# A change to a kernel

A Trainium2 kernel in Tile. Each change is traced through the code before it is run; then its result is given, and at the end why.

## The inputs

From the reference program:

~~~python
D_MODEL = 1024
BATCH = 1
SEQ = 1024
DEPTH = 2
CHUNK = 64
N_EVEN = (DEPTH + 1) // 2
N_ODD = DEPTH // 2
EPS = 1e-6
S5_WIDTH = D_MODEL
S5_GROUP = 16
S5_GROUPS = S5_WIDTH // S5_GROUP
S5_STATE = 64
RET_HEADS = 8
RET_DK = D_MODEL // (2 * RET_HEADS)
RET_DV = D_MODEL // RET_HEADS
RET_QK = RET_HEADS * RET_DK
RET_WIDTH = RET_HEADS * RET_DV
ROPE_BASE = 10000.0
AB_IN = 2 * S5_WIDTH + 2 * RET_QK + 2 * RET_WIDTH
AB_MIX = S5_WIDTH + RET_WIDTH
CONV_WIDTH = D_MODEL
CONV_K = 31
C_IN = 3 * CONV_WIDTH
kernel_name = 'hybrid_s5_retention_conformer_conv'
_drawn_inputs = setup_inputs
def setup_inputs(seed: int = 0) -> dict:
    key = jax.random.key(seed)
    ks = jax.random.split(key, 24)
    f32 = jnp.float32
    nrm = lambda k, shape, s: jax.random.normal(k, shape, f32) * s
    G, N, H = S5_GROUPS, S5_STATE, S5_GROUP
    a_re = -0.5 + nrm(ks[4], (N_EVEN, G, N), 0.01)
    a_im = math.pi * jnp.arange(N, dtype=f32)[None, None, :] + nrm(ks[5], (N_EVEN, G, N), 0.01)
    log_dt = jax.random.uniform(ks[6], (N_EVEN, G), f32, math.log(1e-3), math.log(1e-1))
    return {
        'x': nrm(ks[0], (BATCH, SEQ, D_MODEL), 1.0),
        'norm_g': 1.0 + nrm(ks[1], (DEPTH, D_MODEL), 0.01),
        'final_g': 1.0 + nrm(ks[2], (D_MODEL,), 0.01),
        'w_in_ab': nrm(ks[3], (N_EVEN, D_MODEL, AB_IN), D_MODEL ** -0.5),
        's5_a_re': a_re,
        's5_a_im': a_im,
        's5_log_dt': log_dt,
        's5_b_re': nrm(ks[7], (N_EVEN, G, N, H), (2.0 * H) ** -0.5),
        's5_b_im': nrm(ks[8], (N_EVEN, G, N, H), (2.0 * H) ** -0.5),
        's5_c_re': nrm(ks[9], (N_EVEN, G, H, N), (2.0 * N) ** -0.5),
        's5_c_im': nrm(ks[10], (N_EVEN, G, H, N), (2.0 * N) ** -0.5),
        's5_d': nrm(ks[11], (N_EVEN, S5_WIDTH), 1.0),
        's5_glu_w': nrm(ks[12], (N_EVEN, S5_WIDTH, S5_WIDTH), S5_WIDTH ** -0.5),
        's5_glu_b': nrm(ks[13], (N_EVEN, S5_WIDTH), 0.01),
        'w_out_ab': nrm(ks[14], (N_EVEN, AB_MIX, D_MODEL), AB_MIX ** -0.5),
        'w_in_c': nrm(ks[15], (N_ODD, D_MODEL, C_IN), D_MODEL ** -0.5),
        'conv_w': nrm(ks[16], (N_ODD, CONV_K, CONV_WIDTH), CONV_K ** -0.5),
        'conv_b': nrm(ks[17], (N_ODD, CONV_WIDTH), 0.01),
        'conv_ln_g': 1.0 + nrm(ks[18], (N_ODD, CONV_WIDTH), 0.01),
        'conv_ln_b': nrm(ks[19], (N_ODD, CONV_WIDTH), 0.01),
        'w_out_c': nrm(ks[20], (N_ODD, CONV_WIDTH, D_MODEL), CONV_WIDTH ** -0.5),
    }
def setup_inputs(seed=0):
    import zlib
    import numpy as np
    out = dict(_drawn_inputs(seed))
    spreads = {}
    factors = {'norm_g': 5.542,
     'final_g': 30.85,
     's5_a_re': 64.0,
     's5_a_im': 50.504,
     's5_log_dt': 51.168,
     's5_b_re': 64.0,
     's5_b_im': 64.0,
     's5_c_re': 64.0,
     's5_c_im': 64.0,
     's5_glu_b': 8.0,
     'conv_b': 8.0,
     'conv_ln_g': 49.534,
     'conv_ln_b': 47.93}
    for name, (base, spread) in spreads.items():
        noise = np.random.default_rng([zlib.crc32(name.encode()), seed]).standard_normal(out[name].shape)
        drawn = base * np.exp(spread * noise) if base else spread * noise
        out[name] = __import__('jax').numpy.asarray(drawn.astype(out[name].dtype))
    for name, factor in factors.items():
        out[name] = (out[name] * factor).astype(out[name].dtype)
    return out
~~~

## The kernel

This version passes the check below. Parts that the changes do not touch are left out, as marked.

~~~python
import math
from contextlib import ExitStack, nullcontext, contextmanager
from itertools import chain
import numpy as np
import concourse.bass as bass
import concourse.tile as tile
from concourse import mybir
from concourse.masks import make_identity
F32 = mybir.dt.float32
F32R = mybir.dt.float32r
I32 = mybir.dt.int32
AF = mybir.ActivationFunctionType
# ... lines 13 to 15 left out
P = 128
D = 1024
T = 1024
KB = 8
HALF = 512
NH = 8
EPS = 1e-6
CONV_K = 31
MAGIC = 12582912.0
N0, HOLD = 5, 1
# ... lines 26 to 33 stand in the diff
V_NG0, V_NG1, V_FG, V_GLUB, V_CB, V_LNG, V_LNB = range(7)
class Halves:
    def __init__(self, tiles):
        self.tiles = [t[:].rearrange("p (k n) -> p k n", k=KB // 2) for t in tiles]
    def __getitem__(self, i):
        p, kb, n = i
        return self.tiles[kb // (KB // 2)][p, kb % (KB // 2), n]
class Trunk:
    TAPS = (5, 5)
    def __init__(self, ctx, tc, A, out, dbg=None):
        self.ctx, self.tc, self.nc, self.A, self.out = ctx, tc, tc.nc, A, out
        self.dbg = dbg or {}
    def pool(self, name, bufs=1, space=None, stack=None, side=None):
        kw = {"space": space} if space is not None else {}
        if side is not None:
            kw["side"] = side
        if space is not DRAM:
# ... lines 51 to 54 left out
        return p.tile([P, HALF], F32, name=name, tag="aux" if aux else "mm")
    def vec(self, which, kb):
        return self.vecs[:, which * KB + kb: which * KB + kb + 1]
    def plan(self):
        A = self.A
# ... lines 60 to 66 stand in the diff
        seq += [((gate(i, 0), gate(i, 1)), f"{c}{i}") for i in range(8) for c in ("Sa", "Sb")]
        seq += [((gate(i, 0), gate(i, 1)), f"{c}{i}") for i in SWEEP2 for c in ("Sc", "Sd")]
        seq += [(A["w_glu"][nb], f"glu{nb}") for nb in range(8)]
        def wo(h):
            return [q for nb in range(8) for q in ((A["w_out"][nb], f"wos{nb}_{h}"),
                                                   (A["w_out"][8 + nb], f"wor{nb}_{h}"))]
        def ab(h):
            return [q for nb in range(8) for q in ((A["w_c"][8 + nb], f"cb{nb}_{h}"),
                                                   (A["w_c"][nb], f"ca{nb}_{h}"))]
        def cg(h, nbs):
            return [(A["w_c"][16 + nb], f"cg{nb}_{h}") for nb in nbs]
        seq += wo(0) + wo(1)[:4] + ab(0) + wo(1)[4:] + cg(0, range(G0)) + ab(1) + cg(0, range(G0, 8))
        seq += cg(1, range(G0))
        seq += [(A["w_out_c"][nb], f"woc{nb}_{h}") for h in range(2) for nb in range(8)]
        self.wseq, self.wissued, self.wgot = seq, {}, 0
        self.low_load, self.early_low = {}, None
        self.wnames, self.lo_d = {n for _, n in seq}, {}
        self.last_part = self.gp = None
    def wnext(self, name, ahead=2):
        assert self.wseq[self.wgot][1] == name, (self.wseq[self.wgot][1], name)
        for i in range(self.wgot, min(self.wgot + ahead + 1, len(self.wseq))):
            if i not in self.wissued:
                self.wissued[i] = self.wload(*self.wseq[i])
        self.wgot += 1
        return self.wissued.pop(self.wgot - 1)
# ... lines 92 to 95 left out
    def wload(self, src, name):
# ... lines 97 to 108 left out
    def wload_again(self, src, name, low):
        nc = self.nc
        wf = self.wp.tile([P, D], F32, name=f"wf_{name}", tag="wf", bufs=3)
        wh = self.wp.tile([P, KB, P], F32R, name=f"wh_{name}", tag="wh", bufs=3)
# ... lines 113 to 116 left out
            tiles = [self.op_tile(self.opA, "A1", f"wl{i}_{name}") for i in range(2)]
# ... lines 118 to 120 left out
        wl = self.wp.tile([P, KB, P], F32R, name=f"wl_{name}", tag="wl", bufs=3)
# ... lines 122 to 124 left out
    def wload_sums(self, src, name):
        nc = self.nc
        v, fl, A, B = nc.vector, "p k n -> p (k n)", slice(0, HALF), slice(HALF, D)
# ... lines 128 to 151 left out
        wh = self.wp.tile([P, KB, P], F32R, name=f"wh_{name}", tag="wh", bufs=3)
        wl = self.wp.tile([P, KB, P], F32R, name=f"wl_{name}", tag="wl", bufs=3)
# ... lines 154 to 158 left out
    def product(self, ps, w, half, x, start):
        wh, wl = w
# ... lines 161 to 166 left out
    def wload_pieces(self, src, name, pieces, lo):
        nc = self.nc
        wf = self.wp.tile([P, D], F32, name=f"wf_{name}", tag="wf", bufs=3)
        wh = self.wp.tile([P, KB, P], F32R, name=f"wh_{name}", tag="wh", bufs=3)
        wl = self.wp.tile([P, KB, P], F32R, name=f"wl_{name}", tag="wl", bufs=3)
# ... lines 172 to 180 left out
    def mm3(self, ps, w, kb, x, start, stop):
        nc = self.nc
        wh, wl = w
        xh, xl = x
        nc.tensor.matmul(ps, wh[:, kb, :], xh, start=start, stop=False)
        nc.tensor.matmul(ps, wh[:, kb, :], xl, start=False, stop=False)
        self.last_mm = nc.tensor.matmul(ps, wl[:, kb, :], xh, start=False, stop=stop)
    def gemm(self, ps, w, xs, hold=None):
        seq = [(w, xs, kb) for kb in range(KB)]
        self.gemm_seq(ps, seq, hold)
    def gemm_seq(self, ps, seq, hold=None):
        with ExitStack() as held:
            for i, (w, xs, kb) in enumerate(seq):
                if hold and i in hold:
                    held.enter_context(self.tc.issue_after(hold[i].ins))
                self.mm3(ps, w, kb, (xs[kb][0][:], xs[kb][1][:]), i == 0, i == len(seq) - 1)
    def op_tile(self, pool, tag, name):
        return pool.tile([P, HALF], F32R, name=name, tag=tag)
    def run(self):
        tc, nc, A = self.tc, self.nc, self.A
        self.ps_mm = self.pool("ps_mm", 3, PSUM)
        self.cp = self.pool("cp")
        self.wp = self.pool("wp")
        self.opA = self.pool("opA", 16)
        self.dram = self.pool("dram", 1, DRAM)
        self.ident = self.cp.tile([P, P], F32, name="ident")
        make_identity(nc, self.ident)
        self.ones = self.cp.tile([P, P], F32, name="ones")
        nc.vector.memset(self.ones[:], 1.0)
        self.ones_r = self.cp.tile([P, P], F32R, name="ones_r")
# ... lines 211 to 218 stand in the diff
        self.u_d = dt("u_d", [8, 8, 16, 8, P])
        self.y_d = dt("y_d", [8, 8, 16, 8, P])
        self.k_d = dt("k_d", [8, 112 + P, P])
        self.gs_d = dt("gs_d", [D, T])
        self.gr_d = dt("gr_d", [D, T])
        self.yn_d = dt("yn_d", [D, T])
        self.yr_d = dt("yr_d", [D, T])
# ... lines 226 to 232 stand in the diff
            with ExitStack() as st:
                self.layer0_front(st)
            with ExitStack() as st:
                self.retention(st)
        with ExitStack() as st:
            self.layer0_back_and_layer1(st)
    def layer0_front(self, st):
        tc, nc, A = self.tc, self.nc, self.A
# ... lines 241 to 244 left out
        xs = [[None] * KB for _ in range(2)]
        self.plan()
        ssum = ev.tile([P, T], F32, name="ssum")
        self.vecs = self.cp.tile([P, 7 * KB], F32, name="vecs")
        xt = {}
        def squares(kb):
# ... lines 251 to 254 left out
            sq = ev.tile([P, T], F32, name=f"sq_{kb}", tag="sq", bufs=2)
# ... lines 256 to 260 left out
        for _ in range(WARM):
            nc.tensor.matmul(idle[:, :P], self.ones[:], self.ones[:], start=True, stop=True)
        acc = [self.bank(f"ss{h}") for h in range(2)]
        for kb in range(KB):
# ... lines 265 to 272 left out
            for h in range(2):
# ... lines 274 to 284 left out
                xl_ins = nc.vector.scalar_tensor_tensor(xl[:], t[:, c], g, xh[:].bitcast(F32),
                                                        op0=ALU.mult, op1=ALU.subtract)
                xs[h][kb] = (xh, xl)
            if kb == KB - 2:
                split = xl_ins
# ... lines 290 to 292 left out
        self.xs = xs
# ... lines 294 to 309 left out
        for h in range(2):
            rp = acc[h]
# ... lines 312 to 315 left out
        def scaled(nb, w, name, cb):
            for h in range(2):
                ps = self.bank(f"mm_{name}_{h}", aux=False)
                self.gemm(ps[:], w, xs[h], {2: r_mm[h]} if nb == 2 else None)
                cb(h, ps)
        self.u_evac = {}
        def u_block(nb):
# ... lines 323 to 331 left out
            else:
                scaled(nb, self.wnext(f"u{nb}"), f"u{nb}", evac)
            nc.sync.dma_start(self.u_d[nb].rearrange("j h g m -> (h g) j m"), ut[:])
        def keys_queries(p):
            w, t = {}, {}
            for nm in "kq":
                w[nm] = self.wnext(f"{nm}{p}")
                t[nm] = uv.tile([P, T], F32, name=f"{nm}raw_{p}", tag="ut", bufs=2)
            for h in range(2):
                c = slice(h * HALF, (h + 1) * HALF)
                for nm in "kq":
                    ps = self.bank(f"mm_{nm}{p}_{h}", aux=False)
                    self.gemm(ps[:], w[nm], xs[h])
                    nc.vector.tensor_tensor(t[nm][:, c], ps[:], self.R[:, c], op=ALU.mult)
                yield
            for nm in "kq":
                nc.sync.dma_start(self.kq_d[nm][p * P:(p + 1) * P], t[nm][:])
        def values(s):
# ... lines 350 to 356 stand in the diff
                        kb = 2 * j + k
                        xh, xl = xs[h][kb]
                        nc.tensor.matmul(pss[b][:], xh[:, o], wh[:, k, :], start=kb == 0, stop=False)
                        nc.tensor.matmul(pss[b][:], xh[:, o], wl[:, k, :], start=False, stop=False)
                        nc.tensor.matmul(pss[b][:], xl[:, o], wh[:, k, :], start=False, stop=kb == KB - 1)
# ... lines 362 to 372 left out
        for nb in range(3):
# ... lines 374 to 384 left out
        for nb in range(5, 8):
# ... lines 386 to 388 left out
        xp = self.pool("xprep", 1, stack=st)
        sums = self.operand_sums(xp)
        for B in range(8):
            self.s5_states(B)
# ... lines 393 to 399 stand in the diff
            for _ in unit:
                pass
            for _ in range(2 * (B > 0)):
                next(sums, None)
            if B < 7:
# ... lines 405 to 425 stand in the diff
            nc.sync.dma_start(t[:], self.A["xT"][kb, :, c])
            v.scalar_tensor_tensor(t[:], t[:], self.vec(V_NG0, kb), self.R[:, c], op0=ALU.mult, op1=ALU.mult)
            return t
        for i in range(KB // 2):
            a0, a1 = load(i, 0), load(i, 1)
            t1 = xp.tile([P, HALF], F32, name=f"xt1_{i}", tag="f", bufs=5)
            v.tensor_tensor(t1[:], a1[:], a0[:], op=ALU.subtract)
            keep(t1, "t1", i)
            yield
            keep(a0, "a0", i)
            b1 = load(i + KB // 2, 1)
            keep(b1, "b1", i)
            yield
            v.tensor_tensor(a1[:], b1[:], a1[:], op=ALU.subtract)
            keep(a1, "t3", i)
            b0 = load(i + KB // 2, 0)
            keep(b0, "b0", i)
            yield
            v.tensor_tensor(a0[:], a1[:], a0[:], op=ALU.add)
            keep(a0, "t2", i)
# ... lines 446 to 460 stand in the diff
        return dst[k * P:(k + 1) * P]
    def gates_first(self, gp, i):
        nc, v, X = self.nc, self.nc.vector, self.X
        wa = self.wnext(f"Sa{i}")
        x = self.bank(f"mm_g{i}x", aux=False)
        self.product(x, wa, 0, X["a0"], True)
        s1 = gp.tile([P, HALF], F32, name=f"gp1_{i}", tag="p1", bufs=1)
        nc.scalar.copy(s1[:], x[:])
        wb = self.wnext(f"Sb{i}", ahead=1)
        z = self.bank(f"mm_g{i}z", aux=False)
        self.product(z, wb, 1, X["t2"], True)
        def part(q):
# ... lines 473 to 476 left out
            else:
                self.parts[i].append(t)
        part(0)
        self.wahead(2)
        self.product(x, wa, 1, X["b0"], False)
        t = gp.tile([P, HALF], F32, name=f"gc11_{i}", tag="gc", bufs=3)
        nc.scalar.copy(t[:], x[:])
        nc.sync.dma_start(self.gate_rows(i, 0)[:, :HALF], t[:])
        self.product(z, wb, 0, X["t1"], False)
# ... lines 486 to 492 left out
    def gates_second(self, gp, i):
        nc, v, X = self.nc, self.nc.vector, self.X
# ... lines 495 to 514 left out
    def square_sum(self, pool, t, nb, h, key, accs):
# ... lines 516 to 527 left out
        else:
            accs[(key, h)].append(sq[:])
    def chained(self, made, last=None):
        for ins in made:
            if last is not None:
# ... lines 533 to 541 left out
            yield
            self.tc.cur_priority = old
        return cm()
    def token_sums(self, terms):
        terms = [(ps[:, b * 64:(b + 1) * 64], a[:, b * P:(b + 1) * P]) for ps, a in terms
# ... lines 547 to 561 stand in the diff
        self.last_diag = self.nc.vector.tensor_tensor(
            dg, self.ident[:].unsqueeze(1).broadcast_to([P, nb, P]), r4.unsqueeze(2).broadcast_to([P, nb, P]), op=ALU.mult)
        self.last_spread = self.nc.tensor.matmul(ps, self.ones[:], dg.rearrange("p b t -> p (b t)"), start=True, stop=True)
    def rstd(self, parts, pool, name, idle=0):
        nc = self.nc
        n = parts[0].shape[1]
        nb = n // P
# ... lines 569 to 575 left out
        r4 = pool.tile([P, 4], F32, name=f"{name}_r4", tag="r4", bufs=2)[:, :nb]
        self.rsqrt(r4, ps[:, 0:64 * nb].rearrange("p (b x) -> p b x", x=64)[:, :, 0], 1.0 / D)
        rp = self.bank(f"{name}_R")
        with self.tc.issue_after(self.last_idle.ins) if idle else nullcontext():
            self.spread(rp[:, :n], r4, pool, name)
        return rp
    def s5_params(self, sp, tp):
        nc, A = self.nc, self.A
        v = nc.vector
        n_ = [0]
        NP = 32
        def t(shape=(NP,), dt=F32, keep=None):
            n_[0] += 1
            if keep:
                return sp.tile([P, *shape], dt, name=keep)
            return tp.tile([P, *shape], dt, name=f"s5t{n_[0]}", tag=f"s5t_{'x'.join(map(str, shape))}_{dt}",
                           bufs=4 if shape[0] in (3, 4, 8) else 8)
# ... lines 593 to 600 left out
        def load(name, shape, pool=sp):
# ... lines 602 to 653 left out
        q4 = t((2, NP))
# ... lines 655 to 684 left out
        def cmul(orr, oi, ar, ai, brr, bii, shape, eng=v):
            t1, t2, t3, t4 = t(shape), t(shape), t(shape), t(shape)
# ... lines 687 to 728 left out
        with self.tc.issue_after(self.last_phase.ins):
# ... lines 730 to 732 left out
            den, t2 = t(), t()
# ... lines 734 to 753 left out
        gp = nc.gpsimd
# ... lines 755 to 762 left out
    def outer(self, B, o_r, o_i, ar, ai, br, bi, view, op_r=ALU.subtract, op_i=ALU.add):
        gp = self.nc.gpsimd
        for o, op, (a0, b0), (a1, b1) in ((o_r, op_r, (ar, br), (ai, bi)), (o_i, op_i, (ar, bi), (ai, br))):
# ... lines 766 to 771 left out
        gp, v = nc.gpsimd, nc.vector
# ... lines 773 to 791 left out
    def s5_states(self, B):
        nc, w = self.nc, self.s5
        gp, v = nc.gpsimd, nc.vector
# ... lines 795 to 818 left out
        t2, t4 = (fl(self.big(f"m{i}_{B}", "tmpV", 4)) for i in range(2))
        v.tensor_tensor(t2, vi, ts, op=ALU.mult)
        v.tensor_tensor(t4, vr, ts, op=ALU.mult)
        v.tensor_tensor(vr, vr, tc, op=ALU.mult)
        v.tensor_tensor(vi, vi, tc, op=ALU.mult)
        v.tensor_tensor(vr, vr, t2, op=ALU.add)
        v.tensor_tensor(vi, vi, t4, op=ALU.subtract)
# ... lines 826 to 831 left out
        t2, t3 = (self.big(f"d{i}_{B}", "tmpV", 4) for i in range(2))
        v.tensor_tensor(c0(t2), c0(zi), c0(Ts), op=ALU.mult)
        v.tensor_tensor(c0(t3), c0(zr), c0(Ts), op=ALU.mult)
# ... lines 835 to 858 left out
    def s5_out(self, B):
# ... lines 860 to 876 left out
        for g2 in range(2):
            nc.scalar.copy(yb[:].rearrange("p (q g) m -> p q g m", g=2)[:, :, g2, :],
                           ps[g2][:].rearrange("p (q m) -> p q m", q=4))
        nc.sync.dma_start(self.y_d[B].rearrange("i h g m -> (i h) g m"), yb[:])
    def y_pass(self, rp, cb):
        nc = self.nc
        yt = rp.tile([P, 8, P], F32, name=f"yp_{cb}", tag="yp", bufs=1)
        nc.sync.dma_start(yt[:], self.y_d[cb].rearrange("i h g m -> (h g) i m"))
        yn = rp.tile([P, P, 8], F32, name=f"yn_{cb}", tag="ynt", bufs=1)
        nc.scalar.activation(yn[:], yt[:].rearrange("p i m -> p m i"), AF.Gelu_apprx_tanh)
        nc.sync.dma_start(self.yn_d[cb * P:(cb + 1) * P], yn[:].rearrange("p m i -> p (m i)"))
    def retention(self, st):
        nc, A = self.nc, self.A
        rp = self.rp = self.pool("ret", 1, stack=st)
        early = ExitStack()
        rq = self.rq = self.pool("retq", 1, stack=early, side="right")
        gp = self.gp = self.pool("gates", 1, stack=st)
# ... lines 894 to 897 left out
            f()
        self.rk = rq.tile([P, 2, T], F32, name="ropek")
        nc.sync.dma_start(self.rk[:], A["rope_k"])
        self.mask = rp.tile([P, NH, P], F32, name="retmask")
# ... lines 902 to 912 stand in the diff
            K, Q, qadds = self.ret_rotate(pair)
            V = self.ret_values(pair)
            for f in chunks[pair]:
                f()
            with ExitStack() as held:
                if pair:
                    held.enter_context(self.tc.issue_after(self.last_rs.ins))
                for cb in (2 * pair, 2 * pair + 1):
                    self.y_pass(rq, cb)
            def turned():
                if pair == 3:
                    early.close()
                    self.lp = self.pool("l1", side="right")
            self.ret_heads(pair, K, Q, qadds, V, turned)
        for f in chunks[4]:
# ... lines 928 to 935 stand in the diff
            raw = self.rq.tile([P, T], F32, name=f"{nm}raw_{pair}", tag="raw", bufs=2)
            nc.sync.dma_start(raw[:], src)
            swp = self.rq.tile([P, T], F32, name=f"{nm}swp_{pair}", tag="swp", bufs=2)
            o = rp.tile([P, T], F32, name=f"{nm}rot_{pair}", tag=f"{nm}rot", bufs=1)
            for b in range(4):
                s = b ^ 1
                nc.sync.dma_start(swp[32 * b:32 * b + 32, :], src[32 * s:32 * s + 32, :])
            for c in cs:
                nc.gpsimd.tensor_tensor(raw[:, c], raw[:, c], tab[:, 0, c], op=ALU.mult)
            for c in cs:
# ... lines 946 to 952 stand in the diff
    def ret_values(self, pair):
        vt = self.rp.tile([P, 8, 256], F32, name=f"v_{pair}", tag="v", bufs=1)
        self.nc.sync.dma_start(vt[:], self.v_d[:, pair * 256:(pair + 1) * 256].rearrange("(b p) n -> p b n", b=8))
        return lambda p, b, hh: vt[:, b, hh * P:(hh + 1) * P]
    def ret_heads(self, pair, K, Q, qadds, V, turned):
        nc, rp = self.nc, self.rp
        v = nc.vector
        kt = rp.tile([P, 8, P], F32, name=f"kt_{pair}", tag="kt", bufs=1)
        for hf in range(2):
            ps = self.bank(f"ktp{hf}_{pair}")
# ... lines 963 to 965 left out
            kd = self.kdec[:, 2 * pair:2 * pair + 2, :].rearrange("p h d -> p (h d)")
            self.last_kt = v.tensor_tensor(kt[:, 4 * hf:4 * hf + 4, :], ps[:].rearrange("p (b d) -> p b d", b=4),
                                           kd.unsqueeze(1).broadcast_to([P, 4, P]), op=ALU.mult)
        with self.tc.issue_after(self.last_kt.ins):
            for add in qadds:
                add()
        turned()
        S = rp.tile([P, 8, P], F32, name=f"S_{pair}", tag="S", bufs=1)
        for hf in range(2):
            ps = self.bank(f"kv{hf}_{pair}")
            for b4 in range(4):
# ... lines 977 to 979 left out
                for hh in range(2):
                    r = slice(64 * hh, 64 * hh + 64)
                    nc.tensor.matmul(ps[r, b4 * P:(b4 + 1) * P], kt[:, b, r], V(pair, b, hh),
# ... lines 983 to 995 left out
        for hf in range(2):
# ... lines 997 to 1002 left out
            for hh in range(2):
                self.masked[hf] = v.tensor_tensor(
                    sc[hh][:, 4 * hf:4 * hf + 4, :], sps[hh][:].rearrange("p (b i) -> p b i", b=4),
                    self.mask[:, 2 * pair + hh, :].unsqueeze(1).broadcast_to([P, 4, P]), op=ALU.mult)
        gts = []
        for hh in range(2):
            h = 2 * pair + hh
            gts.append(rp.tile([P, T], F32, name=f"grl_{h}", tag="grl", bufs=2))
        todo = []
        for hf in range(2):
            pss = [self.bank(f"ro{hf}_{2 * pair + hh}") for hh in range(2)]
            def products():
# ... lines 1015 to 1021 left out
                for hh in range(2):
                    for b4 in range(4):
                        b = 4 * hf + b4
                        yield nc.tensor.matmul(pss[hh][:, b4 * P:(b4 + 1) * P], sc[hh][:, b, :],
                                               V(pair, b, hh), start=False, stop=b4 == 3)
            last_ro = self.chained(products())
            ons = []
            for hh in range(2):
                h, ps = 2 * pair + hh, pss[hh]
                st6 = rp.tile([P, 4, 6], F32, name=f"st_{h}_{hf}", tag="bst", bufs=2)
                mv = rp.tile([P, 4, 2], F32, name=f"mv_{h}_{hf}", tag="bmv", bufs=2)
                for b4 in range(4):
# ... lines 1034 to 1040 stand in the diff
                                                   rs[:, b4:b4 + 1], op0=ALU.subtract, op1=ALU.mult)
                ons.append(on)
            todo.append(ons)
            for hb in ((), (0, 1))[hf]:
                for hh in (1, 0):
                    tp = self.bank(f"rt{hb}_{2 * pair + hh}")
# ... lines 1047 to 1049 left out
                    nc.scalar.copy(gts[hh][:, c], tp[:])
        for hh in range(2):
            h = 2 * pair + hh
            nc.sync.dma_start(self.yr_d[h * P:(h + 1) * P], gts[hh][:])
    def split(self, src, hi, lo, eng, behind=None):
        self.nc.scalar.copy(hi[:], src)
        with self.tc.issue_after(behind.ins) if behind else nullcontext():
            eng.tensor_tensor(lo[:], src, hi[:].bitcast(F32), op=ALU.subtract)
    def layer0_back_and_layer1(self, st):
        nc, A = self.nc, self.A
        v, gp = nc.vector, nc.gpsimd
        lp = self.lp
# ... lines 1062 to 1066 left out
        def load_split(src, name, halves):
            res = [[], []]
            def put(kb, h, f):
                a, b = (self.op_tile(self.opA, f"A{h}", f"{name}{q}{kb}_{h}") for q in "hl")
                self.split(f, a, b, v, None if halves or h == 0 else self.last_kt if kb < 6 else self.masked[0])
                res[h].append((a, b))
            for h in range(2):
                for kb in range(KB):
                    if halves:
                        f = lp.tile([P, HALF], F32, name=f"{name}f{kb}_{h}", tag="tp", bufs=3)[:]
                        with self.tc.issue_after(ygs[5 + 6 * h].ins):
                            nc.sync.dma_start(f, src[rows(kb), hs(h)])
                        g = lp.tile([P, HALF], F32, name=f"{name}g{kb}_{h}", tag=("cs", "pilot", "cq", "sq")[kb % 4], bufs=1)[:]
# ... lines 1080 to 1083 left out
                    else:
                        f = lp.tile([P, HALF], F32, name=f"{name}f{kb}_{h}", tag="u", bufs=5)[:]
                        nc.sync.dma_start(f, src[rows(kb), hs(h)])
                    put(kb, h, f)
            return res
        hgb = self.cp.tile([P, KB], F32, name="hgb")
        v.tensor_scalar(hgb[:], self.vecs[:, V_GLUB * KB:(V_GLUB + 1) * KB], 0.5, None, op0=ALU.mult)
        ys_in = load_split(self.yn_d, "y", False)
        ys = [[None] * KB for _ in range(2)]
        ws, ygs = {}, []
        order = [(n, h) for h in range(2) for n in range(2)]
        order += [(n, h) for n in range(2, 6) for h in range(2)] + [(6, 0), (7, 0), (6, 1), (7, 1)]
# ... lines 1096 to 1102 stand in the diff
            nc.scalar.activation(yg[:], yg[:], AF.Silu)
# ... lines 1104 to 1110 stand in the diff
            nc.scalar.mul(a[:], sg[:], 0.5)
            glu_end = v.scalar_tensor_tensor(b[:], sg[:], 0.5, a[:].bitcast(F32), op0=ALU.mult, op1=ALU.subtract)
            ys[h][nb] = (a, b)
        yr = load_split(self.yr_d, "yr", True)
        hx = [None, None]
        accs = {}
        def w_out(h, nbs):
            for nb in nbs:
                xt = lp.tile([P, HALF], F32, name=f"xr{nb}_{h}", tag="ld", bufs=2)
                nc.sync.dma_start(xt[:], A["xT"][nb, :, hs(h)])
                ws = self.wnext(f"wos{nb}_{h}")
                wr = self.wnext(f"wor{nb}_{h}")
                ps = self.bank(f"mm_wo{nb}_{h}", aux=False)
                seq = [(ws, ys[h], kb) for kb in range(KB)] + [(wr, yr[h], kb) for kb in range(KB)]
                if nb == 0:
                    seq.append(seq.pop(KB - 1))
                self.gemm_seq(ps[:], seq, self.hold if h and nb == 0 else None)
                t = lp.tile([P, HALF], F32, name=f"x1_{nb}_{h}", tag="ev", bufs=3)
                v.tensor_tensor(t[:], ps[:], xt[:], op=ALU.add)
                nc.sync.dma_start(self.x1_d[rows(nb), hs(h)], t[:])
                self.square_sum(lp, t, nb, h, "s1", accs)
        def h1(h):
            rp = self.rstd(accs[("s1", h)], lp, f"r1_{h}")
            res = []
            for kb in range(KB):
                t = (opB.tile([P, HALF], F32, name=f"x1n{kb}_{h}", tag="B1") if h else
                     lp.tile([P, HALF], F32, name=f"x1n{kb}_{h}", **({"tag": "u", "bufs": 5} if kb < 5 else
# ... lines 1138 to 1141 left out
                a, b = (self.op_tile(self.opA, f"A{h}", f"h1{q}{kb}_{h}") for q in "hl")
# ... lines 1143 to 1150 left out
        def ab(h):
            for nb in range(8):
# ... lines 1153 to 1155 left out
                sg = lp.tile([P, HALF], F32, name=f"sb{nb}_{h}", tag="ev", bufs=3)
# ... lines 1157 to 1169 left out
        def gates(halves, nbs, hold={}):
            for nb in nbs:
                wg = self.wnext(f"cg{nb}_{halves[0]}")
                for h in halves:
                    pg = self.bank(f"mm_g{nb}_{h}", aux=False)
                    self.gemm(pg[:], wg, hx[h], hold.get(nb) if len(halves) == 1 else None)
                    sg = lp.tile([P, HALF], F32, name=f"sgg{nb}_{h}", tag="ev", bufs=3)
# ... lines 1177 to 1186 left out
        def conv(h, n2):
            accs_, outs, us, s0s = [], [], [], []
            late = h == 0 and n2 == 0
            for nb in (n2, n2 + 1):
                u = ub[h][nb]
                with self.at(105000 + 100000 * h + 100 * nb):
                    s0 = lp.tile([P, HALF], F32, name=f"tp{nb}_{h}_0", tag="tp", bufs=3)
                    nc.scalar.activation(s0[:], u[:, 0:HALF], AF.Identity, scale=cw[:, nb, 0:1],
                                         bias=self.vec(V_CB, nb))
# ... lines 1196 to 1206 left out
                outs.append(opB.tile([P, HALF], F32, name=f"co{nb}_{h}", tag="B0"))
            for k in range(NT[h], CONV_K):
                for i, nb in enumerate((n2, n2 + 1)):
                    dst = outs[i] if k == CONV_K - 1 else accs_[i]
# ... lines 1211 to 1231 left out
        def csquare(h, nb):
            sq = (self.opA.tile([P, HALF], F32, name=f"cvq{nb}_{h}", tag="A1") if h else
                  lp.tile([P, HALF], F32, name=f"cvq{nb}_{h}", tag="sq", bufs=1))
            nc.scalar.activation(sq[:], cv[h][nb][:], AF.Square)
            return sq
        def conv_center(h):
            acc = lp.tile([P, HALF], F32, name=f"cq_{h}", tag="cq", bufs=1)
            for nb in range(4):
                c = cv[h][nb]
                gp.tensor_tensor(c[:], c[:], pilot[h][:], op=ALU.subtract)
# ... lines 1242 to 1245 left out
            sm = lp.tile([P, HALF], F32, name=f"cs2_{h}", tag="cs", bufs=1)
# ... lines 1247 to 1256 left out
        def conv_norm(h):
# ... lines 1258 to 1260 left out
            s1, s2 = st[:, 0:256], st[:, 256:512]
            if h == 0:
                gp.tensor_tensor(sm[:], sm[:], cv[h][7][:], op=ALU.add)
                gp.tensor_tensor(acc[:], acc[:], q7[:], op=ALU.add)
                self.token_sums([(s1, sm[:]), (s2, acc[:])])
# ... lines 1266 to 1273 stand in the diff
            self.rsqrt(r4, v4)
            v.tensor_tensor(d4, d4, r4, op=ALU.mult)
            Rp = ps_cv.tile([P, HALF], F32, name=f"cR_{h}", tag="cn")
            self.spread(Rp[:], r4, lp, f"cR_{h}")
            Dp = ps_cv.tile([P, HALF], F32, name=f"cD_{h}", tag="cn")
            self.spread(Dp[:], d4, lp, f"cD_{h}", *(("tp", 3) if h else ("dg", 1)))
            self.norm_mm[h] = self.last_stat, self.last_spread
            R = lp.tile([P, HALF], F32, name=f"RL_{h}", tag="cq", bufs=1)
            dl = lp.tile([P, HALF], F32, name=f"dl_{h}", tag="cs", bufs=1)
            for nb in range(8):
                c = cv[h][nb]
                e1, e = (v, gp) if h == 0 else (gp, gp) if nb in (3, 5, 7) else (v, v)
                z = ps_cv.tile([P, HALF], F32, name=f"zz{nb}_{h}", tag="cv") if e is v else c
                e1.tensor_tensor(z[:], c[:], (R if e1 is gp else Rp)[:], op=ALU.mult)
                if nb == 0:
                    nc.scalar.copy(R[:], Rp[:])
                    nc.scalar.copy(dl[:], Dp[:])
                e.tensor_tensor(z[:], z[:], dl[:], op=ALU.subtract)
                nc.scalar.activation(z[:], z[:], AF.Silu, scale=self.vec(V_LNG, nb), bias=self.vec(V_LNB, nb))
                g = lp.tile([P, HALF], F32, name=f"gl{nb}_{h}", **({"tag": "tp", "bufs": 3} if h else
                                                                   {"tag": "ld", "bufs": 2}))
# ... lines 1295 to 1297 left out
                pt = (self.opA, "A1") if h and nb == 7 else (opB, f"B{1 - h}")
                a, b = (self.op_tile(*pt, f"z{q}{nb}_{h}") for q in "hl")
                self.split(z[:], a, b, e)
# ... lines 1301 to 1303 left out
        def w_out_c(h, nb, cols, hold=None):
# ... lines 1305 to 1325 left out
        def final_norm(h, c):
# ... lines 1327 to 1329 left out
            rp = self.rstd([final[h][nb][1][:, c] for nb in ((0, KB - 1) if h else (0,))], lp, f"rf_{h}_{c.start}",
# ... lines 1331 to 1414 left out
def _blocks(w):
    n = w.shape[1] // P
    return np.ascontiguousarray(w.reshape(KB, P, n, P).transpose(2, 1, 0, 3))
def _shape_constants():
    f = np.float32
    c = {}
    half = 32
    freqs = (f(10000.0) ** (-np.arange(half, dtype=f) / f(half))).astype(f)
    ang = (np.arange(T, dtype=f)[None, :] * freqs[:, None]).astype(f).astype(np.float64)
    cos, sin = np.cos(ang), np.sin(ang)
    rope = np.stack([np.concatenate([cos, cos] * 2, 0), np.concatenate([-sin, sin] * 2, 0)], 1)
# ... lines 1426 to 1434 stand in the diff
    c["ret_mask"] = m.astype(f)
    c["ret_kdec"] = np.repeat((gam[None, :] ** (127.0 - i)[:, None])[:, :, None], 64, axis=2).astype(f)
    c["ret_g128"] = np.repeat((gam ** 128.0).reshape(4, 2).T, 64, axis=0).astype(f)
    m01 = np.ones((P, P), f)
    m01[:, 0] = 0.0
    c["s5_m01"] = m01
    return {k: np.ascontiguousarray(v) for k, v in c.items()}
def layout(inp):
    inp = {k: np.asarray(v) for k, v in inp.items()}
    f = np.float32
    A = {}
    A["xT"] = inp["x"][0].T.reshape(KB, P, T)
    w = inp["w_in_ab"][0]
    s5p = np.arange(D).reshape(8, 8, 16).transpose(0, 2, 1).reshape(D)
    order = np.concatenate([w[:, 0:1024][:, s5p], w[:, 1024:2048][:, s5p], w[:, 4096:5120], w[:, 2048:3072]],
                           axis=1)
    A["w_ab"] = _blocks(order)
    A["w_v"] = w[:, 3072:4096].reshape(4, 2, P, 2, HALF).transpose(3, 0, 2, 1, 4).reshape(8, P, KB, P)
    A["w_glu"] = _blocks(inp["s5_glu_w"][0][s5p][:, s5p])
    wo = inp["w_out_ab"][0]
    A["w_out"] = np.concatenate([_blocks(wo[:1024][s5p]), _blocks(wo[1024:])], 0)
    A["w_c"] = _blocks(inp["w_in_c"][0])
    A["w_out_c"] = _blocks(inp["w_out_c"][0])
    col = lambda v: v.reshape(KB, P).T
    A["vecs"] = np.concatenate([col(inp["norm_g"][0]), col(inp["norm_g"][1]), col(inp["final_g"]),
                                col(inp["s5_glu_b"][0][s5p]), col(inp["conv_b"][0]), col(inp["conv_ln_g"][0]),
                                col(inp["conv_ln_b"][0])], axis=1)
    A["conv_w"] = inp["conv_w"][0].reshape(CONV_K, KB, P).transpose(2, 1, 0)
    gn = lambda a: a.reshape(32, 2, 64).transpose(1, 2, 0).reshape(P, 32)
    ldt = np.broadcast_to(inp["s5_log_dt"][0][:, None], (64, 64))
# ... lines 1465 to 1482 left out
def body(tc, A, out, dbg=None):
# ... lines 1484 to 1490 left out
    A = {k: nc.dram_tensor(k, v.shape, F32, kind="ExternalInput").ap() for k, v in arrays.items()}
# ... lines 1492 to 1496 left out
~~~

## The check

Each version is built for the chip and then run in the instruction-level simulator with its race detector on. The run must end, and the outputs must be finite and agree with the reference within bounds. A version can fail by a data race, a semaphore race, a deadlock, NaN or inf, wrong values, a read of memory that it has not written, or a refusal by the build. The simulator fills memory that was never written with NaN and refuses most reads of bytes that still belong to an earlier tile. Tile gives a tile its slot at its first write; tiles of one tag take their slots in the order in which the code first writes them, while other ready work may be reordered; a deadlock over slots is found when the kernel is built. The race detector takes semaphore waits and drains, with what follows from them, as order. Queue order serves between TensorE's matmuls and transposes, except in the row-tile case below; on another engine it does not order a compute instruction's write after an earlier compute instruction's read, whatever the distance. It also counts as data races, when nothing orders them, two engines on one PSUM bank and 32-partition quadrant, reads included; two matmuls from different row tiles of one tiling mode into one bank and quadrant; and two Pool instructions in which different Q7 cores both read or both write the same 16 partitions, the cores being counted from each operand's start partition. A wait on an engine's compute instruction covers its earlier compute instructions. Most reads of SBUF or PSUM bytes last written under another tensor's name are refused, padding included.

## Change 1, to the kernel above

~~~diff
--- before.py
+++ after.py
@@ -26,8 +26,8 @@
 WARM = 14
 WAIT = 8
 IDLE = 5
-TWICE = ("wo", "cb", "ca", "cg")
-LO_V = {"u4", "u5", "u6", "v0_", "v1_", "v2_", "v3_", "wos", "wor"}
+TWICE = ("wo", "cb", "ca", "cg", "v0", "v1")
+LO_V = {"u4", "u5", "u6", "v0", "v1", "wos", "wor"}
 G0 = 3
 SWEEP2 = (7, 0, 1, 2, 3, 4, 5, 6)
 UNITS = (("v", 0), ("kq", 0), ("kq", 1), ("v", 2), ("kq", 2), ("kq", 3), ("v", 1), ("v", 3))
@@ -60,7 +60,7 @@
         seq = [(A["w_ab"][nb], f"u{nb}") for nb in range(8)]
         for nm, s in UNITS:
             if nm == "v":
-                seq += [(A["w_v"][4 * (s // 2) + j], f"v{s}_{j}") for j in range(4)]
+                seq += [(A["w_v"][4 * (s // 2) + j], f"v{s // 2}{j}_{s % 2}") for j in range(4)]
             else:
                 seq += [(A["w_ab"][28 + s], f"k{s}"), (A["w_ab"][24 + s], f"q{s}")]
         gate = lambda i, n: A["w_ab"][8 + 2 * i + n]
@@ -211,8 +211,6 @@
         nc.vector.tensor_copy(self.ones_r[:], self.ones[:])
         self.epst = self.cp.tile([P, 1], F32, name="epst")
         nc.vector.memset(self.epst[:], EPS)
-        self.mhalf = self.cp.tile([P, KB], F32, name="mhalf")
-        nc.vector.memset(self.mhalf[:], -0.5)
         self.warm = self.cp.tile([P, 1], F32, name="warm")
         nc.scalar.copy(self.warm[:], self.ones[:, 0:1])
         dt = lambda n, shape: self.dram.tile(shape, F32, name=n)
@@ -226,7 +224,7 @@
         self.x1_d = dt("x1_d", [D, T])
         self.kq_d = {n: dt(f"{n}_d", [HALF, T]) for n in "kq"}
         self.v_d = dt("v_d", [T, D])
-        self.x_d = {n: dt(f"x_{n}_d", [KB // 2, P, 2, HALF]) for n in ("a0", "b0", "b1", "t1", "t2", "t3", "t4")}
+        self.x_d = {n: dt(f"x_{n}_d", [KB // 2, P, HALF]) for n in ("a0", "b0", "b1", "t1", "t2", "t3", "t4")}
         self.part_d = dt("part_d", [8, 2, P, HALF])
         with ExitStack() as mid:
             self.ps_aux = self.pool("ps_aux", 5, PSUM, stack=mid)
@@ -350,7 +348,7 @@
             n, h = s // 2, s % 2
             pss = [self.bank(f"mm_v{s}_{b}", aux=b == 3) for b in range(4)]
             for j in range(4):
-                wh, wl = (t[:].rearrange("p (k a) n -> p k (a n)", a=4) for t in self.wnext(f"v{s}_{j}"))
+                wh, wl = (t[:].rearrange("p (k a) n -> p k (a n)", a=4) for t in self.wnext(f"v{n}{j}_{h}"))
                 for b in range(4):
                     o = slice(b * P, (b + 1) * P)
                     for k in range(2):
@@ -393,7 +391,7 @@
             nm, s = UNITS[B]
             unit = keys_queries(s) if nm == "kq" else values(s)
             next(unit)
-            for _ in range((B > 0) + (B > 3)):
+            for _ in range(B in (2, 3, 4, 5)):
                 next(sums, None)
             if B:
                 self.s5_out(B - 1)
@@ -405,21 +403,16 @@
                 self.s5_tables(B + 1)
             if B == 5:
                 self.X = {}
-                self.load_set("a0", "A0")
-                self.load_set("t2", "A0")
+                for n in ("a0", "t2"):
+                    self.load_set(n, "A0", xp, "f", 5)
         self.s5_out(7)
-        self.load_set("b0", "A1")
-        self.load_set("t1", "A1")
+        for n in ("b0", "t1"):
+            self.load_set(n, "A1", xp, "f", 5)
     def operand_sums(self, xp):
         nc = self.nc
         v = nc.vector
         def keep(f, name, i):
-            hi = xp.tile([P, HALF], F32R, name=f"{name}h_{i}", tag="hi", bufs=2)
-            lo = xp.tile([P, HALF], F32R, name=f"{name}l_{i}", tag="lo", bufs=1)
-            nc.scalar.copy(hi[:], f[:])
-            v.tensor_tensor(lo[:], f[:], hi[:].bitcast(F32), op=ALU.subtract)
-            for q, t in enumerate((hi, lo)):
-                nc.sync.dma_start(self.x_d[name][i, :, q, :], t[:].bitcast(F32))
+            nc.sync.dma_start(self.x_d[name][i], f[:])
         def load(kb, h):
             c = slice(h * HALF, (h + 1) * HALF)
             t = xp.tile([P, HALF], F32, name=f"xn{kb}_{h}", tag="f", bufs=5)
@@ -446,15 +439,15 @@
             v.tensor_tensor(b0[:], b0[:], a0[:], op=ALU.subtract)
             keep(b0, "t4", i)
             yield
-    def load_set(self, name, tag):
+    def load_set(self, name, tag, pool, ftag, bufs):
+        nc = self.nc
         self.X[name] = []
         for i in range(KB // 2):
-            pair = []
-            for q in range(2):
-                t = self.op_tile(self.opA, tag, f"X{name}{'hl'[q]}_{i}")
-                self.nc.sync.dma_start(t[:].bitcast(F32), self.x_d[name][i, :, q, :])
-                pair.append(t)
-            self.X[name].append(pair)
+            f = pool.tile([P, HALF], F32, name=f"X{name}f_{i}", tag=ftag, bufs=bufs)
+            nc.sync.dma_start(f[:], self.x_d[name][i])
+            hi, lo = (self.op_tile(self.opA, tag, f"X{name}{q}_{i}") for q in "hl")
+            self.split(f[:], hi, lo, nc.vector)
+            self.X[name].append((hi, lo))
     def gate_rows(self, i, n):
         dst = self.gs_d if i < 4 else self.gr_d
         k = (2 * i + n) % 8
@@ -547,15 +540,11 @@
                  for b in range(a.shape[1] // P)]
         for i, (o, a) in enumerate(terms):
             self.last_stat = self.nc.tensor.matmul(o, a, self.ones[:, :64], start=i == 0, stop=i == len(terms) - 1)
-    def rsqrt(self, dst, src, scale=1.0, pool=False):
+    def rsqrt(self, dst, src, scale=1.0, eps=None):
         nc = self.nc
-        if pool:
-            nc.vector.tensor_scalar(dst, src, scale, EPS, op0=ALU.mult, op1=ALU.add)
-            nc.gpsimd.tensor_tensor(dst, dst, self.mhalf[:, :dst.shape[1]], op=ALU.pow)
-        else:
-            root = nc.scalar.activation(dst, src, AF.Sqrt, scale=scale, bias=self.epst[:])
-            nc.vector.reciprocal(dst, dst)
-            return root
+        root = nc.scalar.activation(dst, src, AF.Sqrt, scale=scale, bias=self.epst[:] if eps is None else eps)
+        nc.vector.reciprocal(dst, dst)
+        return root
     def spread(self, ps, r4, pool, name, tag="dg", bufs=1):
         nb = r4.shape[1]
         dg = pool.tile([P, 4, P], F32, name=f"{name}_dg", tag=tag, bufs=bufs)[:, :nb, :]
@@ -902,11 +891,13 @@
         nc.sync.dma_start(self.mask[:], A["ret_mask"])
         self.kdec = rp.tile([P, NH, 64], F32, name="kdec")
         nc.sync.dma_start(self.kdec[:], A["ret_kdec"])
+        self.reps = rp.tile([P, NH], F32, name="reteps")
+        nc.sync.dma_start(self.reps[:], A["ret_eps"])
         self.g128 = rp.tile([P, 4], F32, name="g128")
         nc.sync.dma_start(self.g128[:], A["ret_g128"])
         def sets(*names):
             for name, tag in names:
-                self.load_set(name, tag)
+                self.load_set(name, tag, gp, "xs", 2)
         chunks = [first[2:3], first[3:6],
                   first[6:] + [lambda: self.load_parts(gp, SWEEP2[1]), lambda: sets(("t3", "A0"), ("b1", "A1"), ("t4", "A1"))], second[:4], second[4:]]
         for pair in range(4):
@@ -928,8 +919,6 @@
             f()
     def ret_rotate(self, pair):
         nc, A, rp = self.nc, self.A, self.rp
-        tq = self.rq.tile([P, 2, T], F32, name=f"ropeq_{pair}", tag="ropeq", bufs=1)
-        nc.sync.dma_start(tq[:], A["rope_q"][pair])
         cs = [slice(h * HALF, (h + 1) * HALF) for h in range(2)]
         def turn(nm, tab):
             src = self.kq_d[nm][pair * P:(pair + 1) * P]
@@ -946,7 +935,7 @@
                 nc.vector.tensor_tensor(swp[:, c], swp[:, c], tab[:, 1, c], op=ALU.mult)
             return o, [lambda c=c: nc.vector.tensor_tensor(o[:, c], raw[:, c], swp[:, c], op=ALU.add) for c in cs]
         krot, kadds = turn("k", self.rk)
-        qrot, qadds = turn("q", tq)
+        qrot, qadds = turn("q", self.rk)
         for add in kadds + qadds:
             add()
         return krot, qrot, ()
@@ -1034,7 +1023,7 @@
                     v.bn_stats(st6[:, b4, :], ps[:, b4 * P:(b4 + 1) * P])
                     v.bn_aggr(mv[:, b4, :], st6[:, b4, :])
                 rs = rp.tile([P, 4], F32, name=f"rs_{h}_{hf}", tag="brs", bufs=2)
-                self.last_rs = self.rsqrt(rs[:], mv[:, :, 1])
+                self.last_rs = self.rsqrt(rs[:], mv[:, :, 1], eps=self.reps[:, h:h + 1])
                 on = rp.tile([P, 4, P], F32, name=f"on_{h}_{hf}", tag="on", bufs=3)
                 for b4 in range(4):
                     v.tensor_scalar(on[:, b4, :], ps[:, b4 * P:(b4 + 1) * P], mv[:, b4, 0:1],
@@ -1096,7 +1085,7 @@
         for nb, h in order:
             if h == 0:
                 ws[nb] = self.wnext(f"glu{nb}")
-            yg = lp.tile([P, HALF], F32, name=f"yg{nb}_{h}", tag="ld", bufs=2)
+            yg = lp.tile([P, HALF], F32, name=f"yg{nb}_{h}", tag="u", bufs=5)
             ygs.append(nc.sync.dma_start(yg[:], self.gs_d[rows(nb), hs(h)]))
             yn = lp.tile([P, HALF], F32, name=f"yn{nb}_{h}", tag="ev", bufs=3)
             nc.sync.dma_start(yn[:], self.yn_d[rows(nb), hs(h)])
@@ -1104,7 +1093,7 @@
             gp.tensor_tensor(yg[:], yg[:], yn[:], op=ALU.mult)
             ps = self.bank(f"mm_glu{nb}_{h}", aux=False)
             self.gemm(ps[:], ws[nb], ys_in[h])
-            sg = lp.tile([P, HALF], F32, name=f"sg{nb}_{h}", tag="u", bufs=5)
+            sg = lp.tile([P, HALF], F32, name=f"sg{nb}_{h}", tag="ld", bufs=2)
             nc.scalar.activation(sg[:], ps[:], AF.Tanh, scale=0.5, bias=hgb[:, nb:nb + 1])
             v.scalar_tensor_tensor(sg[:], sg[:], 1.0, yg[:], op0=ALU.add, op1=ALU.mult)
             a, b = (self.op_tile(opB, f"B{h}", f"ys{q}{nb}_{h}") for q in "hl")
@@ -1266,8 +1255,8 @@
             else:
                 self.token_sums([(s1, sm[:]), (s2, acc[:]), (s1, cv[h][7][:]), (s2, q7[:])])
             st4 = st[:].rearrange("p (k b x) -> p k b x", k=2, x=64)
-            t4 = [lp.tile([P, 4], F32, name=f"cn4_{i}_{h}", tag=f"cn4_{i}", bufs=1) for i in range(4)]
-            d4, q4, v4, r4 = (t[:] for t in t4)
+            t4 = lp.tile([P, 4, 4], F32, name=f"cn4_{h}", tag="cn4", bufs=1)
+            d4, q4, v4, r4 = (t4[:, i, :] for i in range(4))
             nc.scalar.activation(q4, st4[:, 0, :, 0], AF.Square, scale=1.0 / D)
             nc.scalar.mul(d4, st4[:, 0, :, 0], 1.0 / D)
             v.scalar_tensor_tensor(v4, st4[:, 1, :, 0], 1.0 / D, q4, op0=ALU.mult, op1=ALU.subtract)
@@ -1426,9 +1415,7 @@
     c["rope_k"] = rope.astype(f)
     gam = 1.0 - 2.0 ** (-5.0 - np.arange(NH, dtype=np.float64))
     i = np.arange(P, dtype=np.float64)
-    qd = 0.125 * gam[:, None] ** ((np.arange(T) % P)[None, :] + 1.0)
-    qdec = np.repeat(qd.reshape(4, 2, 1, T), 64, axis=2).reshape(4, P, 1, T)
-    c["rope_q"] = (rope[None] * qdec).astype(f)
+    c["ret_eps"] = (EPS / (0.125 * gam[None, :] ** (i + 1.0)[:, None]) ** 2).astype(f)
     jj, ii = np.meshgrid(i, i, indexing="ij")
     ok = ~((ii < 64) & (jj >= 64))
     m = np.where(ok[:, None, :], gam[None, :, None] ** (np.abs(ii - jj) - (ii + 1.0))[:, None, :], 0.0)
~~~

### Trace

1. The diff, in order.
 - `TWICE`, `LO_V` and `plan`: the value weights are renamed from `v{s}_{j}` to `v{n}{j}_{h}`, and their prefixes join `TWICE`. `values` asks for the new names.
 - `mhalf` goes, 32 bytes per partition.
 - `x_d` tiles shrink from [4, P, 2, 512] to [4, P, 512].
 - The S5 loop advances `sums` by `range(B in (2, 3, 4, 5))` instead of `(B > 0) + (B > 3)`.
 - `load_set` takes a pool and tag ("f" with 5 slots, or "xs" with 2). It loads fp32 and splits on chip, and `keep` becomes a single DMA.
 - `rsqrt` loses its `pool` form and gains `eps`. `reps` [P, 8] and `ret_eps` are new, and `rope_q` with tag "ropeq" goes.
 - `yg` moves to tag "u" and `sg` to tag "ld".
 - Four `cn4_i` tiles become one [P, 4, 4] tile.

2. Weight names. UNITS gives ("v",0), ("v",2), ("v",1), ("v",3). The plan therefore holds v00_0..v03_0, then v10_0..v13_0, then v00_1..v03_1, then v10_1..v13_1. `values(s)` uses n = s // 2 and h = s % 2, so s = 2 asks for v1j_0 and s = 1 asks for v0j_1. The assertion in `wnext` holds. The source block `4 * (s // 2) + j` is equal for each _0/_1 pair, so a second use may reuse the first's low part, and _0 precedes _1 in both families. The dispatch that reads `TWICE` and `LO_V` is left out (lines 97 to 108), so nothing further rests on it.

3. Layout of the stored sums. `keep` writes `self.x_d[name][i]`, [P, 512], from `f[:]`, [P, 512]. `load_set` reads the same slice under the same name. The shapes agree.

4. Does each slice get written before `load_set` reads it? The generator `operand_sums` has four yields per i and runs i = 0..3, so there are 16 segments:
 - segment 4i+1 loads a0 and a1 and stores t1;
 - segment 4i+2 stores a0 and b1;
 - segment 4i+3 stores t3 and b0;
 - segment 4i+4 computes `v.tensor_tensor(a0[:], a1[:], a0[:], op=ALU.add)`, then `keep(a0, "t2", i)`, then stores t4.
 A `next` runs one segment.

5. Count of the old advances. B = 0 gives 0. B = 1, 2, 3 give 1 + 2 = 3 each, 9 in all. B = 4 gives 2 + 2, making 13. B = 5 gives 2 + 2, making 17. All 16 segments were traced before `if B == 5` in the old version, which fits it passing.

6. Count of the new advances. The unchanged `for _ in range(2 * (B > 0))` still gives 2 for B > 0. B = 0: 0. B = 1: 0 + 2 = 2. B = 2: 1 + 2 makes 5. B = 3 makes 8. B = 4 makes 11. B = 5: 1 + 2 makes 14. Segments 15 and 16 come only in B = 6, whose two advances make 16.

7. Could another line advance `sums` first? `sums` is a local of `layer0_front`. The loop from `self.s5_states(B)` through `self.s5_tables(B + 1)` is printed whole, and its calls receive only B. No third advance exists.

8. Consequence at B = 5. `for n in ("a0", "t2"): self.load_set(n, "A0", xp, "f", 5)` reads x_d["a0"][0..3] and x_d["t2"][0..3]. Slice a0[3] is stored by segment 14, just in time. Slice t2[3] is stored by segment 16, which is traced in B = 6. So `nc.sync.dma_start(f[:], self.x_d[name][i])` for t2, i = 3 is traced with no earlier write to that slice. Dependencies follow trace order, so the later store becomes a write after this read and must wait for it. The read comes first on every schedule.

9. What the read finds. `x_d` tiles come from `dt("x_t2_d", ...)` in the DRAM pool, each under its own name. Slice [3] of t2 has no other writer, so it holds the simulator's NaN fill. It would go on through `self.split` into Xt2 hi and lo, and `gates_first` uses it in `self.product(z, wb, 1, X["t2"], True)`.

10. Would a slot deadlock stop the build earlier? At B = 5 the "f" ring of 5 holds a0, a1 and b1 of i = 3. The slot of t1_3 is freed by its store, and one more comes from the finished i = 2. The eight Xf tiles pass through these two. Their splits need "A0" slots, freed when the products on xs[0] end. The last of those is kq 3 at B = 5, since B = 6 and 7 are v with h = 1. None of that waits on segment 15, so b0_3 gets a slot later. No cycle.

11. The b0 and t1 sets load after `self.s5_out(7)`, when all 16 segments are traced. The "A1" slots are freed by the last value unit. In retention, "xs" has 2 slots and each Xf is released by its own split. These close.

12. Retention epsilon. The query loses the factor s = 0.125·gam^(i+1), so the product is 1/s larger and its variance 1/s² larger. `EPS / (...) ** 2` matches, indexed by the token within a block on partitions, as in `ps[:, b4 * P:(b4 + 1) * P]`. `bias=self.reps[:, h:h + 1]` is a [P, 1] fp32 SBUF operand, the pointer form the Trainium skill gives for ACTIVATE (ScalarE: Activation LUTs), and its DMA is traced before the pairs. `self.rk` has the shape of the old q table and contains no decay.

13. The remaining places. `rsqrt(r4, v4)` in `conv_norm` never used `pool`. `t4[:, i, :]` is [P, 4], written before it is read. For `yg` and `sg`, each yg ends at its own sg product, and sg ends at the split into a and b, so 5 and 2 slots cycle. Space: xprep loses 6 KiB (hi 2, lo 1) and "retq" loses 8 KiB, while "xs" adds 4 KiB in the gates pool.

14. Weighing. The naming, epsilon and slot changes close. The advance count does not: 14 segments against the 16 needed puts the read of x_d["t2"][3] ahead of its only write, on every schedule. It is ordered by the dependency, so it is no race. It is a read of never-written DRAM, whose NaN fill would also show downstream. The forecast is a failure by that read.

Verdict before the run: it reads memory that it has not written, or goes out of bounds (chance of passing: 4 in 100).

### Result

The version produced NaN or inf.

~~~text
NonfiniteError: x_t2_d_97 has 65536 nan elements, 100%
~~~

## Trying a fix

Step 8 found this fault. The message's `x_t2_d` is the tensor read by `load_set("t2", ...)` at B = 5, and its 65536 elements are one [128, 512] slice, all NaN. That fits slice 3, whose store waits for segment 16, while step 6 counts 14 segments.

~~~diff
--- before.py
+++ after.py
@@ -392,5 +392,5 @@
             unit = keys_queries(s) if nm == "kq" else values(s)
             next(unit)
-            for _ in range(B in (2, 3, 4, 5)):
+            for _ in range((B > 1) + (B > 3)):
                 next(sums, None)
             if B:
~~~

With the two later advances from B = 1 on, the running counts are 2, 5, 8, 12 and 16 at B = 1 to 5, so all slices of a0 and t2 are stored before the load is traced. At B = 6 and 7 `next(sums, None)` finds an exhausted generator. No tile or space is added, and the "f" ring has no unfinished segment left at the load. The remaining risk is a fault hidden in later code, such as the renamed weights or the moved tags. Chance of passing: 88 in 100.

The patched version passed the check.

The pass confirms that 16 segments traced by B = 5 cure the fault. The patched version was not run on a chip. It gives up a little of the change: one more advance each at B = 4 and 5, still one fewer than before at B = 1. Loading t2 after the loop should also serve, untested. The forecast's "exhausted generator" is inexact: the first `next` at B = 6 resumes after the last `yield` and ends it.

## Why change 1 failed

The deciding rule is that a read depends only on writes traced before it. It comes from the code's order and Tile's dependency tracking, which makes the later store wait behind the read.

`if B == 5:` also stands in the passing kernel. There `(B > 0) + (B > 3)` together with `2 * (B > 0)` gave 17 advances by that point, enough for all 16 segments.

A chip would be harmed too (not run). The code fixes the order, so the DMA would fetch whatever HBM held and use it as gate operand t2. The simulator's NaN fill only exposes it.

The trace in hindsight. Steps 6 and 8 decided it. Recounted, the old 3 + 3 + 3 + 4 + 4 = 17 and the new 2 + 3 + 3 + 3 + 3 = 14 both stand, as do 6, 8 and 4 KiB in step 13.

One sentence of step 7 is false: the loop's calls do not receive only B. `keys_queries(s)` and `values(s)` receive s, and both are nested in `layer0_front`, so they could reach `sums` by closure. `keys_queries` is printed whole and does not, but the end of `values` is left out. The step's conclusion fits both runs.

The message appears at the DRAM slice itself; the travel through `self.split` in step 9 was not needed for it. The first run shows that the build accepted the kernel, which settles the slot cycle of step 10 and the space for that version. The patched version passed with the new names, the epsilon and the `yg`/`sg` tags in place, so the check finds no fault in them. Step 2 left the `TWICE` dispatch open because its lines are left out.

To carry over. When a change alters how often an interleaved generator is advanced, count the advances traced before each consumer of its stores and compare them with the number of the segment that stores the last slice the consumer reads. A consumer traced before that store reads what the slice held before, which is unwritten memory where nothing else wrote it, and Tile's dependencies do not move it later.
